# A change to a kernel

A Trainium2 kernel in Tile. Each change is traced through the code before it is run; then its result is given, and at the end why.

## The inputs

From the reference program:

~~~python
D_MODEL = 1024
BATCH = 1
SEQ = 1024
DEPTH = 2
CTX_LEN = 256
GRID_W = 64
ROPE_THETA = 10000.0
EPS = 1e-6
NEG_INF = -1e30
F32 = jnp.float32
ATTN_BLOCK = 128
MLA_HEADS = 4
MLA_Q_LORA = 256
MLA_KV_LORA = 256
MLA_NOPE = 128
MLA_ROPE = 64
MLA_V = 128
CMLP_GROUPS = 4
CMLP_GROUP_DIM = 128
CMLP_CHUNK = 128
CMLP_WIDTH = CMLP_GROUPS * CMLP_GROUP_DIM
RET_HEADS = 4
RET_QK = 64
RET_V = 128
RET_CHUNK = 128
RET_QK_W = RET_HEADS * RET_QK
RET_V_W = RET_HEADS * RET_V
SWA_Q_HEADS = 8
SWA_KV_HEADS = 2
SWA_HEAD_DIM = 64
SWA_WINDOW = 128
SWA_BLOCK = 128
SWA_Q_W = SWA_Q_HEADS * SWA_HEAD_DIM
SWA_KV_W = SWA_KV_HEADS * SWA_HEAD_DIM
FFN_HIDDEN = -(-8 * D_MODEL // (3 * 256)) * 256
AB_KV_WIDTH = MLA_KV_LORA + MLA_ROPE
AB_IN = AB_KV_WIDTH + MLA_Q_LORA + 2 * CMLP_WIDTH
AB_OUT = MLA_HEADS * MLA_V + CMLP_WIDTH
CD_KV_WIDTH = RET_QK_W + RET_V_W + 2 * SWA_KV_W
CD_IN = CD_KV_WIDTH + RET_QK_W + RET_V_W + SWA_Q_W
CD_OUT = RET_V_W + SWA_Q_W
N_EVEN = (DEPTH + 1) // 2
def setup_inputs(seed: int = 0) -> dict:
    key = jax.random.key(seed)
    ks = iter(jax.random.split(key, 32))
    D = D_MODEL
    def nrm(shape, s):
        return jax.random.normal(next(ks), shape, F32) * s
    decay_logit = jnp.asarray(np.log(2.0 ** (5 + np.arange(RET_HEADS)) - 1.0), dtype=F32)
    return dict(
        x=nrm((BATCH, SEQ, D), 1.0),
        c=nrm((BATCH, D), 1.0),
        ctx=nrm((BATCH, CTX_LEN, D), 1.0),
        c_ctx=nrm((D,), 1.0),
        ada_w=nrm((DEPTH, D, 6 * D), 0.5 * D ** -0.5),
        ada_b=nrm((DEPTH, 6 * D), 0.02),
        norm_mix=1.0 + nrm((DEPTH, D), 0.02),
        norm_ffn=1.0 + nrm((DEPTH, D), 0.02),
        norm_final=1.0 + nrm((D,), 0.02),
        ffn_in=nrm((DEPTH, D, 2 * FFN_HIDDEN), D ** -0.5),
        ffn_out=nrm((DEPTH, FFN_HIDDEN, D), FFN_HIDDEN ** -0.5),
        ab_in=nrm((N_EVEN, D, AB_IN), D ** -0.5),
        ab_out=nrm((N_EVEN, AB_OUT, D), AB_OUT ** -0.5),
        mla_q_norm=1.0 + nrm((N_EVEN, MLA_Q_LORA), 0.02),
        mla_kv_norm=1.0 + nrm((N_EVEN, MLA_KV_LORA), 0.02),
        mla_wq_b=nrm((N_EVEN, MLA_Q_LORA, MLA_HEADS * (MLA_NOPE + MLA_ROPE)), MLA_Q_LORA ** -0.5),
        mla_wkv_b=nrm((N_EVEN, MLA_KV_LORA, MLA_HEADS * (MLA_NOPE + MLA_V)), MLA_KV_LORA ** -0.5),
        cmlp_v_norm=1.0 + nrm((N_EVEN, CMLP_WIDTH), 0.02),
        cmlp_ws=nrm((N_EVEN, CMLP_GROUPS, CMLP_CHUNK, CMLP_CHUNK), CMLP_CHUNK ** -0.5),
        cmlp_bs=1.0 + nrm((N_EVEN, CMLP_GROUPS, CMLP_CHUNK), 0.02),
        cd_in=nrm((N_ODD, D, CD_IN), D ** -0.5),
        cd_out=nrm((N_ODD, CD_OUT, D), CD_OUT ** -0.5),
        ret_decay_fwd=decay_logit + nrm((N_ODD, RET_HEADS), 0.05),
        ret_decay_bwd=decay_logit + nrm((N_ODD, RET_HEADS), 0.05),
        ret_norm=1.0 + nrm((N_ODD, RET_V_W), 0.02),
        swa_sink=nrm((N_ODD, SWA_Q_HEADS), 0.5),
    )
def setup_inputs(seed=0):
    import zlib
    import numpy as np
    out = dict(_drawn_inputs(seed))
    spreads = {}
    factors = {'norm_mix': 7.396,
     'norm_ffn': 6.637,
     'norm_final': 3.012,
     'mla_q_norm': 8.0,
     'mla_kv_norm': 8.0,
     'mla_wq_b': 3.489,
     'cmlp_v_norm': 8.0,
     'cmlp_bs': 8.0,
     'ret_norm': 8.0,
     'swa_sink': 8.0}
    for name, (base, spread) in spreads.items():
        noise = np.random.default_rng([zlib.crc32(name.encode()), seed]).standard_normal(out[name].shape)
        drawn = base * np.exp(spread * noise) if base else spread * noise
        out[name] = jnp.asarray(drawn.astype(out[name].dtype))
    for name, factor in factors.items():
        out[name] = (out[name] * factor).astype(out[name].dtype)
    return out
~~~

## The kernel

This version passes the check below. Parts that the changes do not touch are left out, as marked.

~~~python
import math
from contextlib import ExitStack
import numpy as np
import concourse.bass as bass
import concourse.tile as tile
from concourse import mybir
from concourse.masks import make_identity
F32 = mybir.dt.float32
F32R = mybir.dt.float32r
BF16 = mybir.dt.bfloat16
AF = mybir.ActivationFunctionType
ALU = mybir.AluOpType
AX = mybir.AxisListType
PSUM = bass.MemoryType.PSUM
DRAM = bass.MemoryType.DRAM
P = 128
D = 1024
KB = D // P
SEQ = 1024
CTX = 256
HID = 2816
NJ = HID // P
EPS = 1e-6
NEG = -1e30
CH = [(0, 512), (512, 512), (1024, 256)]
MLA_SCALE = (128 + 64) ** -0.5
SWAP = [(i + 16) % 32 for i in range(32)]
SHIFT_M, SCALE_M, GATE_M, SHIFT_F, SCALE_F, GATE_F = range(6)
def f32(ap):
    return ap.bitcast(F32)
def dit(ctx, tc, A, out):
    nc = tc.nc
    es = ExitStack
    sy, ac, ve, po = nc.sync, nc.scalar, nc.vector, nc.gpsimd
    te = nc.tensor
    def pool(stack, name, bufs=1, space=None, side=None):
        kw = dict(name=name, bufs=bufs, reuse_waits="tile")
        if side is not None:
            kw["side"] = side
        if space is not None:
            kw["space"] = space
        if space == DRAM:
            kw.pop("reuse_waits")
        return stack.enter_context(tc.tile_pool(**kw))
    uid = [0]
    def T(p, shape, tag, dt=F32, bufs=None):
        uid[0] += 1
        kw = {} if bufs is None else dict(bufs=bufs)
        return p.tile(list(shape), dt, tag=tag, name=f"{tag}_{uid[0]}", **kw)
    cst = pool(ctx, "cst")
    t2p = [None]
    dram = pool(ctx, "dram", space=DRAM)
    act = pool(ctx, "act")
    sAda = es()
    pada = pool(sAda, "pada", side="right")
# ... lines 56 to 80 left out
    def split(hi, lo, src, heng="act", leng="dve"):
        if heng == "act":
            ac.activation(hi, src, AF.Identity)
        else:
            ve.tensor_copy(hi, src)
        if leng == "dve":
            ve.tensor_tensor(lo, src, f32(hi), op=ALU.subtract)
        else:
            po.tensor_tensor(lo, src, f32(hi), op=ALU.subtract)
# ... lines 90 to 99 left out
        if (l, typ) not in mods:
# ... lines 101 to 107 left out
    def ada_scale(l, typ, s, b0, b1):
        if typ in (SCALE_M, SCALE_F):
            g = col("nmix" if typ == SCALE_M else "nffn", 16)[:, l * KB + b0 : l * KB + b1]
            ve.scalar_tensor_tensor(s, s, 1.0, g.unsqueeze(2).to_broadcast(list(s.shape)), op0=ALU.add, op1=ALU.mult)
    def ada_block(l, typ, b, whichs):
        blk = typ * KB + b
        if (l, typ) not in parts:
            parts[l, typ] = T(cst, [P, KB, 2, 2], f"pt_{l}{typ}")
        for h in range(2):
            w = T(pada, [P, 512], "adaw", bufs=2)
            with tc.issue_after(mark[0]):
# ... lines 119 to 129 left out
        ve.tensor_tensor(s, s, ada_cols(l, typ, 0, KB).to_broadcast([P, KB, n]), op=ALU.add)
        ada_scale(l, typ, s, 0, KB)
    ada_pending = []
    mark = [None]
    def ada_bg(n):
        for _ in range(min(n, len(ada_pending))):
            ada_pending.pop(0)()
    def ada_queue(l, typ, whichs):
        for b in range(KB):
            ada_pending.append(lambda b=b: ada_block(l, typ, b, whichs))
        ada_pending.append(lambda: ada_finish(l, typ, len(whichs)))
    class Rms:
# ... lines 142 to 150 left out
        def add(self, src):
            n = self.n
            self.count += 1
            if self.ps is not None:
                sq = t2k()
                self.last = ac.activation(sq[:, :n], src, AF.Square).ins
                te.matmul(self.ps, ones, sq[:, :n], start=self.count == 1, stop=self.count == self.total)
                return
            if self.acc is None:
                self.acc = t2k("acc")
                self.last = ac.activation(self.acc[:, :n], src, AF.Square).ins
                return
            sq = t2k()
            self.last = ac.activation(sq[:, :n], src, AF.Square).ins
            if self.count > self.early:
                self.late.append(sq)
# ... lines 167 to 174 left out
                for i, t in enumerate(terms):
                    te.matmul(ps, ones, t[:, :n], start=i == 0, stop=i == len(terms) - 1)
            self.summed = True
        def finish(self, in_order=False):
            n = self.n
            if not self.summed:
                self.sums()
            ps = self.ps
            r0, t = t2k()[:, :n], t2k()[:, :n]
            with es() if in_order else tc.issue_after(self.last):
                pl = ac.preload_act_table_set("natural_log_exp_and_others").ins
            with es() if in_order else tc.issue_after(pl):
                ac.activation(r0, ps, AF.Ln, bias=self.e)
            ac.activation(r0, r0, AF.Exp, scale=-0.5)
            ac.activation(t, r0, AF.Square)
            ve.scalar_tensor_tensor(t, ps, self.e, t, op0=ALU.add, op1=ALU.mult)
            self.r = t2k("rstd")
            ve.scalar_tensor_tensor(self.r[:, :n], t, -3.0, r0, op0=ALU.add, op1=ALU.mult)
        def apply(self, src, a, b, hi, lo):
            n = self.n
            t = t2k()
            ve.scalar_tensor_tensor(t[:, :n], src, a, self.r[:, :n], op0=ALU.mult, op1=ALU.mult)
            if b is None:
                b = 0.0
                ac.activation(hi, t[:, :n], AF.Identity)
            else:
                ac.activation(hi, t[:, :n], AF.Identity, bias=b)
            ve.scalar_tensor_tensor(lo, t[:, :n], b, f32(hi), op0=ALU.add, op1=ALU.subtract)
    def act_tile(c, shape, dt=F32R):
        return T(act, shape, "a16" if CH[c][1] == 512 else "a8", dt, 4 if CH[c][1] == 512 else 2)
    def act_pair(c):
        n = CH[c][1]
        return act_tile(c, [P, 8, n]), act_tile(c, [P, 8, n])
    wpools = []
    wnext = [0]
# ... lines 210 to 223 stand in the diff
            mark[0] = dma_after(after, raw, src)
        hi = T(wp, [P, 1024], "wh", F32R, bufs=bufs)
        lo = T(wp, [P, 1024], "wl", F32R, bufs=bufs)
        split(hi, lo, raw, "act", leng)
        return hi, lo
    def mmk(ps, w, xp, n, order):
        for i, k in enumerate(order):
            ks = slice(k * P, k * P + P)
            mm3(ps[:, :n], w[0][:, ks], w[1][:, ks], xp[0][:, k], xp[1][:, k], i == 0, i == KB - 1)
    deferred = []
    def run_deferred():
        if deferred:
            deferred.pop(0)()
    LATE = [4, 5, 6, 7, 0, 1, 2, 3]
    def mm_blk(w, c, xn, pop=True, order=range(KB)):
        while c not in xn:
            run_deferred()
        ps = T(pp, [P, 512], "ps")
        mmk(ps, w, xn[c], CH[c][1], order)
        if pop:
            run_deferred()
        return ps[:, : CH[c][1]]
    ocd = [T(dram, [P, 8, n], f"oc{c}") for c, (_, n) in enumerate(CH)]
    psA = es()
    pp = pool(psA, "psA", bufs=8, space=PSUM)
    sA = es()
    bc_c = pool(sA, "pcc")
    cond["c"] = T(bc_c, [P, D], "cond_c")
    sB = es()
    t2_pool(sB, "t2a")
    pB = pool(sB, "pB")
    sX = es()
    px = pool(sX, "px0")
    xs = [T(px, [P, 8, n], f"xA{c}") for c, (o, n) in enumerate(CH)]
    def load_cond(key, name):
        sy.dma_start(cond[key], A[name])
        ac.activation(cond[key], cond[key], AF.Silu)
    def load_x(c):
        for h in range(4):
            src = A["ctxT"] if c == 2 else A["xT"][c]
            sy.dma_start(xs[c][:, 2 * h : 2 * h + 2], src[:, 2 * h : 2 * h + 2])
    def load_kslice(src, p_, bufs):
        raw = t2k()
        mark[0] = sy.dma_start(raw, src).ins
        w = T(p_, [P, 2, 512], "wk", F32R, bufs)
# ... lines 269 to 271 left out
    rm = [Rms(n, 1024, KB, KB) for _, n in CH]
    wu = []
    for typ in (SCALE_M, SHIFT_M):
        mod_tile(0, typ)
    MIX = (SCALE_M, SHIFT_M)
    stage = [act_tile(1, [P, 4, 1024], F32) for _ in range(2)]
    stage += [T(px, [P, 4, 1024], "stage")]
    stage += [act_tile(2, [P, 2, 1024], F32) for _ in range(2)]
    slots = [(t, i) for t in stage for i in range(t.shape[1])]
# ... lines 281 to 286 left out
        ve.tensor_tensor_reduce(jk, ada_slot(typ, b), cond[which], op0=ALU.mult, op1=ALU.add, scale=1.0, scalar=0.0,
                                accum_out=mods[0, typ][:, b, i : i + 1])
    def ada_done(typ, which, b0, b1):
        i = WI[which]
        m_ = mods[0, typ][:, b0:b1, i : i + 1]
        ve.tensor_tensor(m_, m_, ada_cols(0, typ, b0, b1), op=ALU.add)
        ada_scale(0, typ, m_, b0, b1)
# ... lines 294 to 298 left out
    def ada_start(q):
# ... lines 300 to 302 left out
        for typ in MIX:
            ada_done(typ, "x", 2 * q, 2 * q + 2)
        for b in (2 * q, 2 * q + 1):
            wu.append(load_kslice(A["w_u"][b], pB, 8))
# ... lines 307 to 361 left out
    for typ in MIX:
# ... lines 363 to 366 left out
    sX.close()
    for typ in (GATE_M, SCALE_F, SHIFT_F, GATE_F):
        ada_queue(0, typ, ["x", "c"])
    for typ in (SCALE_M, SHIFT_M):
        ada_queue(1, typ, ["x", "c"])
# ... lines 372 to 378 left out
    u = [T(pBv, [P, 4, n], f"u{c}") for c, (_, n) in enumerate(CH)]
# ... lines 380 to 391 left out
    wl8 = [[T(pB, [P, 1024], "wk", F32R, 8) for _ in range(2)] for _ in range(2)]
# ... lines 393 to 395 left out
    def v_mm(gi):
        c, tbs = G[gi]
        sst[gi] = T(pBv, [P, 4, 4], "ss", bufs=2)
# ... lines 399 to 409 left out
    def v_post(gi):
# ... lines 411 to 428 left out
        sy.dma_start(ocd[c][:, 4:8], u[c])
# ... lines 430 to 437 left out
    ada_bg(6)
    v_mm(0)
    ada_bg(6)
    v_mm(1)
    ada_bg(6)
# ... lines 443 to 450 left out
    sB.close()
    sD = es()
    pD = pool(sD, "pD")
    sC = es()
    t2_pool(sC, "t2c", acc=2, rstd=1)
    pwC = pool(sC, "pwC")
    wpools[:] = [(pwC, 4, 1)]
# ... lines 458 to 469 left out
    pC = pool(sC, "pC")
    lraw = [T(pC, [P, 2, 512], f"lraw{i}") for i in range(2)]
    kvn = [T(pC, [P, 2, 1280], f"kvn{i}", F32R) for i in range(2)]
    wl_ = {}
    lst = {}
    def lat_mm(lat, c):
        if c == 0 and lat:
            wl_[lat] = [load_w(A["w_lat"][lat * 2 + i]) for i in range(2 if lat < 2 else 1)]
        n = CH[c][1]
        if lat == 2:
            lst[lat, c] = mm_blk(wl_[2][0], c, xn)
            deferred.append(lambda: lat_post(lat, c))
            return
        raw = lraw[lat]
# ... lines 484 to 489 left out
        deferred.append(lambda: lat_post(lat, c))
# ... lines 491 to 499 left out
        raw, r = lst[lat, c]
# ... lines 501 to 509 left out
    for i, st in enumerate(steps):
        lat_mm(*st)
        if i == 3:
            with tc.issue_after(mark[0]):
                sy.dma_start(rC, A["ropeC"])
                sy.dma_start(rS, A["ropeS"])
        ada_bg(1)
    wkv = [load_w(A["w_kv"][k]) for k in range(2)]
    run_deferred()
    Kt, Vt = [], []
    for c, (o, n) in enumerate(CH):
        kk = act_tile(c, [P, 8, n])
        vv = act_tile(c, [P, n // 64, 512])
        Kt.append(kk)
        Vt.append(vv)
# ... lines 525 to 536 left out
    sC.close()
    psA.close()
    sE = es()
    psD = es()
    pps = pool(psD, "psS", bufs=2, space=PSUM)
    pp = pool(psD, "psD", bufs=2, space=PSUM)
# ... lines 543 to 584 left out
    def score(qc, h, s):
# ... lines 586 to 600 left out
        st = T(pE, [P, 4], "st", bufs=4)
        ve.tensor_reduce(st[:, 0:1], S[:, :w], axis=AX.X, op=ALU.max)
        ve.tensor_scalar(st[:, 1:2], st[:, 0:1], -MLA_SCALE, None, op0=ALU.mult)
        pt = T(pE, [P, 1280], "P", bufs=2)
# ... lines 605 to 608 left out
    def transp(qc, h, s):
        u_ = U[qc, h]
        nk = 2 if qc == 4 else 10
        if u_["pt"] is None:
            u_["pt"] = []
            for k0 in range(0, nk, 4):
                m = min(4, nk - k0)
                u_["pt"].append(T(pE, [P, m, 2, 256], "pt8" if m == 4 else "pt4", F32R, 3 if m == 4 else 2))
# ... lines 617 to 624 left out
    def pv(qc, h):
# ... lines 626 to 633 left out
        if h == 0:
            ocs[qc] = T(pE, [P, 4, 256], "oc", bufs=1)
        ac.activation(ocs[qc][:, h], ps[:, :256], AF.Identity)
        if h == 3:
            c, o = (2, 0) if qc == 4 else (qc // 2, (qc % 2) * 256)
            mark[0] = sy.dma_start(ocd[c][:, 0:4, o : o + 256], ocs[qc]).ins
        del U[qc, h]
    def load_act(c, srcd, order=range(8)):
        n = CH[c][1]
        hi, lo = act_pair(c)
        for b in order:
            raw = t2k()
            sy.dma_start(raw[:, :n], srcd[c][:, b])
            split(hi[:, b], lo[:, b], raw[:, :n])
        return hi, lo
    acts, wpre = {}, {}
    def prefetch_out():
        acts[0] = load_act(0, ocd, LATE)
# ... lines 652 to 660 left out
    for i, un in enumerate(units):
# ... lines 662 to 670 left out
        ada_bg(2 if i < 6 else 0)
# ... lines 672 to 675 left out
    psD.close()
    sE.close()
    sD.close()
    sA.close()
    def cut(hi, lo, src, bias=None):
        b = 0.0 if bias is None else bias
        ac.activation(hi, src, AF.Identity, bias=b)
        if bias is None:
            ve.tensor_tensor(lo, src, f32(hi), op=ALU.subtract)
        else:
            ve.scalar_tensor_tensor(lo, src, b, f32(hi), op0=ALU.add, op1=ALU.subtract)
# ... lines 687 to 689 left out
    class Halves:
        def __init__(self, p_, *tags, bufs=None):
            self.h = [T(p_, [P, 4, 512], t, F32, (bufs or PXB)[t]) for t in tags]
# ... lines 693 to 699 left out
    def halves(pX):
        return Halves(pX, "w1", "rx"), Halves(pX, "w1", "wo")
    NP = NJ // 2
    NB = -(-NP // 2)
    HI = {n: i for i, n in enumerate(("B11", "B21", "T2", "T3", "T1", "T4", "B22"))}
    SI = {n: i for i, n in enumerate(("S2", "S4", "S3", "S1"))}
    PROD = [("A11", "B11", 0, True, 0, 0), ("A12", "B21", 1, True, 0, 0), ("S2", "T2", 0, False, 0, 4), ("S3", "T3", 1, True, 1, 4),
            ("S1", "T1", 0, False, 1, 4), ("A22", "T4", 1, False, 0, 4), ("S4", "B22", 0, False, 1, 0)]
    STEPS = [(i, b) for i in range(7) for b in range(NB)]
    class Seven:
        def __init__(self, l, xs_, pX, pT, lead):
            self.l, self.x, self.t, self.pX, self.pT, self.lead = l, xs_, {}, pX, pT, lead
            sh = mods[l, SHIFT_F]
# ... lines 713 to 716 left out
            self.xr = [T(dram, [P, 8, 512], f"xr{l}{c}") for c in range(2)]
            self.hd = [T(dram, [P, 7, 2, 512], f"hd{l}{b}") for b in range(NB)]
            self.sd = [T(dram, [P, 4, 2, 512], f"sd{l}{b}") for b in range(NB)]
            self.W1, self.raws, self.pre, self.hid, self.wor, self.ready = {}, {}, {}, {}, {}, {}
            self.nraw, self.t2 = 0, {}
        def spill(self, c, m):
            sy.dma_start(self.xr[c][:, m], self.x[c][:, m])
        def t8(self, shape, dt=F32R):
            return T(self.pT, shape, "tx", dt, 4)
        def alloc(self, name):
# ... lines 727 to 731 left out
            return self.t8([P, 4, 512]), self.t8([P, 4, 512])
        def scaled(self, c, r, k):
            y = self.x[c][:, k]
            ve.scalar_tensor_tensor(y, y, mod(self.l, "x", SCALE_F, k), r.r, op0=ALU.mult, op1=ALU.mult)
        def parts(self, name, at, raws, bias=None):
# ... lines 737 to 774 left out
        def second(self, r, at, which=("T2", "T3", "T1", "T4", "B22"), early=False):
# ... lines 776 to 784 left out
        def raw8(self, shape):
            i = self.nraw % 3
            self.nraw += 1
            return T(self.pX, shape, "rx", F32, 1) if i == 2 else T(self.pA, shape, "raw", F32, 2)
# ... lines 789 to 793 left out
        def load_into(self, raw, j):
            for h in range(2):
                sy.dma_start(raw[:, 2 * h : 2 * h + 2].rearrange("p a n -> p (a n)"), A["w_fi"][self.l, j, h])
            return raw
        def load_fi(self, j):
            if j < NJ:
                self.raws[j] = self.load_into(self.raw8([P, 4, 512]), j)
        def pre_w(self, j, raw, w):
            sy.dma_start(raw, A["w_fi"][self.l, j, 0])
            cut(w[:, 0], w[:, 1], raw.rearrange("p (a n) -> p a n", a=2))
            self.W1[j] = w[:, 0], w[:, 1]
        def split_1(self, j):
            if self.lead <= j < NJ:
                w = T(self.pX, [P, 2, 2, 512], "w1", F32R, 2)
                cut(w[:, 0], w[:, 1], self.raws[j][:, 0:2])
# ... lines 809 to 813 left out
        def front_2(self, j):
            Y = T(pp, [P, 512], "ps")
            self.mm4(Y, self.W1.pop(j), 1, "B21", True, True)
            self.pre[j].append(Y)
        def front_s(self, j):
            s1 = t2k("g0")
            ac.activation(s1, self.pre[j][0], AF.Identity)
            self.pre[j].append(s1)
# ... lines 822 to 826 left out
        def hid_sums(self, p):
            (b11, b12), (b21, b22) = self.hid.pop(2 * p), self.hid.pop(2 * p + 1)
# ... lines 829 to 837 left out
        def wo_load(self, p):
            raw = self.wor[p] = T(self.pX, [P, 4, 512], "wo", F32, 1)
# ... lines 840 to 845 left out
        def wo_store(self, p):
            sy.dma_start(self.sd[p // 2][:, :, p % 2], self.wor.pop(p))
        def main(self, bl):
            outs_ = []
            bk = None
            for j in range(NJ):
                f = j + 2 if self.lead <= j + 2 < NJ else None
# ... lines 853 to 857 left out
                kb = j - NJ + 2
# ... lines 859 to 862 left out
                nx = Back(self, j + 1, self.raws.pop(j + 1)) if j + 1 < NJ else None
                if j:
                    bl = Block(self, j, bk)
# ... lines 866 to 877 left out
                if nx:
                    nx.part(4)
# ... lines 880 to 894 left out
                if nx:
                    nx.part(3)
# ... lines 897 to 906 left out
                if j % 2:
                    self.wo_store(j // 2)
                    outs_.append(self.hid_sums(j // 2))
                bk = nx
# ... lines 911 to 913 left out
        def load_b(self, k):
# ... lines 915 to 925 left out
            mark[0] = sy.dma_start(raw[:, 1, :n], self.hd[b][:, HI[h], :n]).ins
            return raw
        def split_b(self, k, raw):
# ... lines 929 to 932 left out
            else:
                hi, lo = self.t8([P, 2, 2, 512]), self.t8([P, 2, 2, 512])
            cut(hi[:, :, :n], lo[:, :, :n], raw[:, :, :n])
            self.ready[k] = hi, lo
        def out(self, x, last_cuts, added, ended, bg=None):
            bank = {}
            for k, (i, b) in enumerate(STEPS):
                a, h, bk, start, c, m0 = PROD[i]
# ... lines 941 to 944 left out
                if start and b == 0:
                    bank[bk] = [T(pp, [P, 512], "ps") for _ in range(4)]
                hi, lo = self.ready.pop(k)
                n = min(2, NP - 2 * b)
                lastb = b == NB - 1
                for s in last_cuts if lastb and i == 6 else [slice(0, 512)]:
                    for q, mi in [(q, mi) for mi in range(4) for q in range(n)] if lastb else [(q, mi) for q in range(n) for mi in range(4)]:
                        ms = slice(mi * P, mi * P + P)
                        ps = bank[bk][mi]
                        mm3(ps[:, s], hi[:, 0, q, ms], lo[:, 0, q, ms], hi[:, 1, q, s], lo[:, 1, q, s],
                            start and b == 0 and q == 0, lastb and q == n - 1, not start)
                        if lastb and q == n - 1:
                            m = m0 + mi
                            y = x[c][:, m, s]
                            ve.scalar_tensor_tensor(y, ps[:, s], mod(self.l, "x", GATE_F, m), y, op0=ALU.mult, op1=ALU.add)
# ... lines 960 to 962 left out
    class Back:
# ... lines 964 to 969 left out
        def part2(self):
            w = T(self.sv.pA2, [P, 2, 1, 512], "w2", F32R, 2)
            cut(w[:, 0], w[:, 1], self.raw[:, 3:4])
            self.w2 = w[:, 0], w[:, 1]
        def part(self, n):
            w = T(self.sv.pA2, [P, 2, 2, 512], "w34", F32R, 3)
            a = 0 if n == 3 else 2
            cut(w[:, 0], w[:, 1], self.raw[:, a : a + 2])
            setattr(self, f"w{n}", (w[:, 0], w[:, 1]))
    class Block:
        def __init__(self, sv, j, w):
            self.sv, self.j, self.w = sv, j, w
            self.X, self.g0 = sv.pre.pop(j)
# ... lines 983 to 988 left out
            self.Z = T(pp, [P, 512], "ps")
            self.sv.mm4(self.Z, self.w.w4, 0, "T3", True, True)
        def z7(self):
            self.h1 = t2k()
            ac.activation(self.h1, self.Z, AF.Identity)
        def m5(self):
            self.sv.mm4(self.X, self.w.w4, 1, "T1", False, True)
        def c22(self):
            ve.tensor_tensor(self.h1, self.X, self.h1, op=ALU.add)
        def m4(self):
            self.sv.mm4(self.Z, self.w.w2, 0, "T4", False, True)
        def c21(self):
            ve.tensor_tensor(self.h0, self.Z, self.h0, op=ALU.add)
        def gate0(self):
            ve.tensor_tensor(self.h0, self.h0, self.g0, op=ALU.mult)
        def m3(self):
            self.sv.mm4(self.X, self.w.w3, 1, "B22", False, True)
        def gate1(self):
            g1 = t2k("g0")
            ac.activation(g1, self.X, AF.Silu)
            ve.tensor_tensor(self.h1, self.h1, g1, op=ALU.mult)
            self.sv.hid[self.j] = self.h0, self.h1
    def seven_pools(stack, l):
        p_ = t2p[0] = pool(stack, f"pA{l}")
        t2n.update(t2k=7, g0=6)
        t2a.update(rstd="g0", acc="g0")
        return p_
    sAda.close()
    psE = es()
    pp = pool(psE, "psE", bufs=8, space=PSUM)
    sX = es()
    pX = pool(sX, "pX0", side="right")
    sA = es()
    pA = seven_pools(sA, 0)
    sC = es()
# ... lines 1024 to 1032 stand in the diff
        srcx = A["ctxT"] if c == 2 else A["xT"][c]
        for h in range(2):
            sy.dma_start(x[c][:, 4 * h : 4 * h + 4], srcx[:, 4 * h : 4 * h + 4])
    def which(c):
        return "c" if c == 2 else "x"
    class MixerOut:
        def __init__(self, l, wsrc, leng="pool"):
            self.l, self.wsrc, self.leng = l, wsrc, leng
            self.rm, self.xn, self.w = {}, {}, {}
        def load(self, m):
            self.w[m] = load_w(self.wsrc(m), self.leng)
        def block(self, m, c, acts):
            if c not in self.rm:
                self.rm[c] = Rms(CH[c][1], 1024)
            if m not in self.w:
                self.load(m)
            ps = mm_blk(self.w[m], c, acts, order=LATE)
            xm = x[c][:, m]
            ve.scalar_tensor_tensor(xm, ps, mod(self.l, which(c), GATE_M, m), xm, op0=ALU.mult, op1=ALU.add)
            self.rm[c].add(xm)
        def norm(self, c):
            norm_apply(self.xn, self.rm[c], x[c], c, self.l, SCALE_F, SHIFT_F)
        def sweep(self, cs, acts):
            for m in range(8):
                for c in cs:
                    self.block(m, c, acts)
            self.w = {}
    def norm_apply(xn, r, xc, c, l, sc, sh):
        def later():
            r.finish()
            pair = act_pair(c)
            for b in range(KB):
                r.apply(xc[:, b], mod(l, which(c), sc, b), mod(l, which(c), sh, b), pair[0][:, b], pair[1][:, b])
            xn[c] = pair
# ... lines 1067 to 1128 stand in the diff
    sL = es()
    pC = pool(sL, "pC0")
    sv.pA = pA
    couts = [T(pp, [P, 512], "ps") for _ in range(4)]
    def ctx_load(j, what):
        if what == "fi":
            t = act_tile(0, [P, 2, 2, 1024])
            dst = [((t[:, 0, i], t[:, 1, i]), A["w_fi"][0, j, i]) for i in range(2)]
# ... lines 1137 to 1143 stand in the diff
            for k in range(KB):
                ks = slice(k * P, k * P + P)
                mm3(ps[:, i * CTX : i * CTX + CTX], hi[:, ks], lo[:, ks], xn[2][0][:, k], xn[2][1][:, k], k == 0, k == KB - 1)
        g = t2k()
        ac.activation(g[:, :CTX], ps[:, :CTX], AF.Silu)
        ve.tensor_tensor(g[:, :CTX], g[:, :CTX], ps[:, CTX:], op=ALU.mult)
        h = T(pC, [P, 2, CTX], "ch", F32R, 2)
        cut(h[:, 0], h[:, 1], g[:, :CTX])
        chid[j] = h
    def ctx_out(j):
        hi, lo = cw.pop(("fo", j))[0]
        h = chid.pop(j)
        for m in range(KB):
            ms = slice(m * P, m * P + P)
            ps = couts[m // 2][:, m % 2 * CTX : m % 2 * CTX + CTX]
            mm3(ps, hi[:, ms], lo[:, ms], h[:, 0], h[:, 1], j == 0 and m % 2 == 0, j == NJ - 1, True)
# ... lines 1160 to 1168 stand in the diff
        if j + 2 < NJ:
            ctx_load(j + 2, "fi")
        if j:
            ctx_out(j - 1)
        if j == 1:
            mo.rm[1].finish()
        if 2 <= j < 6:
            sv.t1_raw(mo.rm[1], j - 2)
# ... lines 1177 to 1183 stand in the diff
                sv.load_fi(1)
        if j == NJ - 4:
            sv.pre_w(0, T(pC, [P, 1024], "cr", F32, 3), sv.t8([P, 2, 2, 512]))
        if j >= NJ - 2:
            k = j - NJ + 3
            sv.pre_w(k, T(pC, [P, 1024], "cr", F32, 3), sv.t8([P, 2, 2, 512]))
    sv.second(None, None, ("T2",), True)
    ctx_out(NJ - 1)
    ada_bg(1000)
    sL.close()
    sC.close()
    sM = es()
    sM.enter_context(tc.manual_schedule())
    for j in range(3):
        sv.front_1(j)
        sv.front_2(j)
    sW = es()
    pW = sv.pA2 = pool(sW, "pW0")
    bk = Back(sv, 0, sv.raws.pop(0))
    sv.second(None, None, ("T3",), True)
    bk.part2()
    for i in range(4):
        bk.comb(i)
    d = T(pW, [P, 8, CTX], "w34", F32, 3)
    for m in range(KB):
        ac.activation(d[:, m], couts[m // 2][:, m % 2 * CTX : m % 2 * CTX + CTX], AF.Identity, scale=mod(0, "c", GATE_F, m))
# ... lines 1210 to 1220 stand in the diff
    sv.front_3(1)
    sv.front_s(2)
    bl.u1()
    def at0(name, k):
        if (name, k) == ("T4", 0):
            bl.m5()
        if (name, k) == ("T4", 2):
            sv.front_3(2)
            bl.z7()
        if (name, k) == ("B22", 0):
            bl.m4()
        if (name, k) == ("B22", 1):
            bl.c22()
    sv.second(None, at0, ("T4", "B22"), True)
    sv.load_fi(3)
    sv.main(bl)
    sM.close()
    sW.close()
    sB0 = es()
    pxB = pool(sB0, "pxB")
    x = [T(pxB, [P, 8, 512], f"xb{c}") for c in range(2)]
    for c in range(2):
        sy.dma_start(x[c], sv.xr[c])
    xd = [T(dram, [P, 8, 512], f"xd{c}") for c in range(2)]
    rm1, xn1 = {}, {}
    rm1[0] = Rms(512, 1024, KB, 2)
    rm1[1] = Rms(512, 1024, KB, 3)
    for c in range(2):
        rm1[c].eng = ve
    zd = {nm: T(dram, [P, k, 1280], f"z{nm}") for nm, k in (("rk", 2), ("rq", 2), ("rg", 4), ("rv", 4))}
    cdw = [("sk", 0), ("sv", 0), ("rk", 0), ("rk", 1), ("sq", 0), ("sq", 1), ("sq", 2), ("sq", 3), ("rq", 0), ("rq", 1)]
    cdw += [("rv", 0), ("rv", 1), ("rv", 2), ("rv", 3), ("rg", 0), ("rg", 1), ("rg", 2), ("rg", 3)]
    pend = []
    def sk_split(raw, o, n):
        for kv, (a, b) in enumerate(((slice(0, 64), slice(64, P)), (slice(64, P), slice(0, 64)))):
            hi, lo = (kst[kv][t][:, o : o + n] for t in range(2))
            ac.activation(hi[a], raw[a], AF.Identity)
            ac.activation(hi[b], raw[a], AF.Identity)
            ve.tensor_tensor(lo[a], raw[a], f32(hi[a]), op=ALU.subtract)
            ve.tensor_tensor(lo[b], raw[a], f32(hi[a]), op=ALU.subtract)
    def sv_tr(raw, o, n):
        ps = T(pp, [P, 512], "ps")
        nt = n // P
        for t in range(nt):
            te.transpose(ps[:, t * P : t * P + P], raw[:, t * P : t * P + P], ident)
        pv_ = ps[:, :n].rearrange("p (t k d) -> p t k d", t=nt, k=2)
        d = svt[:, o // P : o // P + nt]
        split(d[:, :, :, 0], d[:, :, :, 1], pv_)
    def cd_epi(kind, m):
        def epi(_, c, ps):
            o, n = CH[c]
            if kind == "sq":
                raw = sqT[:, m, o : o + n]
            else:
                raw = t2k()[:, :n]
            ac.activation(raw, ps, AF.Identity)
            while pend:
                pend.pop()()
            if kind not in ("sv", "rv", "rg") and c < 2:
                rope(raw, o, n)
            if kind in ("rk", "rq", "rv", "rg"):
                (ac if kind == "rg" else sy).dma_start(zd[kind][:, m, o : o + n], raw)
            elif kind == "sk":
                pend.append(lambda: sk_split(raw, o, n))
            elif kind == "sv":
                deferred.append(lambda: sv_tr(raw, o, n))
# ... lines 1287 to 1293 stand in the diff
        m_ = mod_tile(1, typ)
        ve.tensor_tensor_reduce(adc[:, 1], w, adc[:, 0], op0=ALU.mult, op1=ALU.add, scale=1.0, scalar=0.0,
                                accum_out=m_[:, b, 0:1])
        if b == KB - 1:
            m_ = m_[:, :, 0:1]
            ve.tensor_tensor(m_, m_, ada_cols(1, typ, 0, KB), op=ALU.add)
            ada_scale(1, typ, m_, 0, KB)
    wt = {}
    def pre_cd(wi):
        raw = T(pX, [P, 1024], "wo", F32, 1)
        sy.dma_start(raw, A["w_cd"][wi])
        w = T(pX, [P, 2, 1024], "w1", F32R, 2)
        cut(w[:, 0], w[:, 1], raw)
        wt[wi] = w[:, 0], w[:, 1]
    def bg0(i, b):
        if (i, b) == (1, 0):
            t = [T(pX, [P, 8, CTX], "w1", F32, 2) for _ in range(2)]
            sy.dma_start(t[0], xc0)
            sy.dma_start(t[1], dc0)
            ve.tensor_tensor(t[0], t[0], t[1], op=ALU.add)
            r = rm1[2] = Rms(CTX, 1024)
            r.eng = ve
            for k in range(KB):
                r.add(t[0][:, k])
            x.append(t[0])
# ... lines 1319 to 1329 stand in the diff
        if i in (1, 5):
            rm1[0].add(x[0][:, m])
        if i in (4, 6):
            rm1[1].add(x[1][:, m])
        if i in (5, 6) and m % 4 == 3:
            sy.dma_start(xd[c][:, m - 3 : m + 1], x[c][:, m - 3 : m + 1])
        if i in (1, 4) and m % 4 == 3:
            sy.dma_start(xd[c][:, m - 3 : m + 1], x[c][:, m - 3 : m + 1])
    def cd_blk(wi, c):
        epis[wi](0, c, mm_blk(wt[wi], c, xn1, False))
    def ended0(i, s):
        if i in (5, 6):
            c = i - 5
            if c:
                cd_blk(10, 2)
            norm_apply(xn1, rm1[c], x[c], c, 1, SCALE_M, SHIFT_M)
            run_deferred()
    sv.out(x, [slice(0, 512)], added0, ended0, bg0)
    xn = xn1
    for wi, c in ((10, 0), (11, 2), (11, 0)):
        cd_blk(wi, c)
    t2p[0] = pT
    t2n["tx"] = 4
    t2a["t2k"] = "tx"
    for wi in (10, 11):
        cd_blk(wi, 1)
    sB0.close()
    sA.close()
    sT.close()
    sX.close()
    sL = es()
    pwA = pool(sL, "pwA")
    SC = 64 ** -0.5
    sG = es()
    pG = pool(sG, "pG")
# ... lines 1365 to 1367 left out
    sH = es()
    pwB = pool(sH, "pwB2")
# ... lines 1370 to 1373 left out
    wpools[:] = [(pwA, 2, 1), (pwB, 2, 1)]
    wnext[0] = 0
    wh_ = {wi: load_w(A["w_cd"][wi]) for wi in (12, 13, 0)}
    sy.dma_start(rC, A["ropeC"])
    rl = sy.dma_start(rS, A["ropeS"]).ins
    wh_[1] = load_w(A["w_cd"][1])
    rl = mark[0]
    for wi in (12, 13, 0, 1, 4, 5, 6, 7, 2, 3):
        w = wh_[wi] if wi in wh_ else load_w(A["w_cd"][wi], after=rl)
        for c in [0, 1, 2] if wi < 4 or wi > 11 else [0]:
            epis[wi](0, c, mm_blk(w, c, xn))
    sH.close()
    psE.close()
    wpools[:] = [(pwA, 2, 1)]
    psI = es()
    pps = pool(psI, "psSw", bufs=2, space=PSUM)
    pp = pool(psI, "psI", bufs=4, space=PSUM)
    sI = es()
# ... lines 1392 to 1424 left out
    def piece(wi, c, load):
        def go():
            if load:
                wcur[0] = load_w(A["w_cd"][wi])
# ... lines 1429 to 1434 left out
    pieces.append(piece(14, 0, True))
# ... lines 1436 to 1439 left out
    def swa_q(i):
# ... lines 1441 to 1443 left out
        for e, (a, b) in enumerate(((slice(0, 64), slice(64, P)), (slice(64, P), slice(0, 64)))):
            src = sqT[a, :, tk]
            ac.activation(qv[a, :, e], src, AF.Identity)
            ve.tensor_tensor(qv[b, :, e], src, f32(qv[a, :, e]), op=ALU.subtract)
# ... lines 1448 to 1451 left out
    def swa_score(i, hp):
# ... lines 1453 to 1456 left out
        sm = T(pI, [P, 2, 640], "sm", bufs=3)
        st = T(pI, [P, 6, 2], "sst", bufs=4)
# ... lines 1459 to 1478 left out
    def swa_tr(i, hp):
        lo, hi = blocks(i)
        nk = hi - lo + 3
        sm = U.pop((i, hp))
        pts = []
        for k0 in range(0, nk, 2):
# ... lines 1485 to 1491 left out
            pts.append(pt)
        V[i, hp] = pts
    def swa_pv(i, hp):
# ... lines 1495 to 1497 left out
        pts = V.pop((i, hp))
# ... lines 1499 to 1503 left out
        bt = T(pI, [P, 256], "bt", bufs=2)
        ac.activation(bt[64:P], acc[64:P, :256], AF.Identity)
        if hp == 0:
            osw[i] = T(pI, [P, 4, P], "osw", bufs=2)
        ve.tensor_tensor(osw[i][0:64, hp], acc[0:64, 0:P], bt[64:P, 0:P], op=ALU.add)
        ve.tensor_tensor(osw[i][64:P, hp], acc[0:64, P:256], bt[64:P, P:256], op=ALU.add)
        if hp == 3:
            (ac if i == 7 else sy).dma_start(ocd[i // 4][:, 4:8, (i % 4) * P : (i % 4) * P + P], osw.pop(i))
# ... lines 1512 to 1529 left out
    sI.close()
    psI.close()
    sG.close()
    psJ = es()
    pp = pool(psJ, "psJ", bufs=8, space=PSUM)
    sF = es()
    sX = es()
    pX = pool(sX, "pX", side="right")
    x = list(halves(pX))
    t2_pool(sF, "t2j", t2k=5)
    sJ = es()
# ... lines 1541 to 1543 left out
    rkc = T(pJ, [P, 2, CTX], "rkc")
# ... lines 1545 to 1558 left out
    def rg_piece(m):
        ac.activation(sg[:, m, :512], mm_blk(load_w(A["w_cd"][14 + m]), 0, xn), AF.Identity)
# ... lines 1561 to 1569 left out
    def st_a(tb):
        rv = T(pJ, [P, 4, P], "rvp", bufs=2)
        with tc.high_priority():
            last_rv[0] = sy.dma_start(rv, zd["rv"][:, :, tb * P : tb * P + P]).ins
        ps = T(pp, [P, 512], "ps")
        for m in range(2):
            src = rk[:, m, tb * P : tb * P + P] if tb < 8 else rkc[:, m, (tb - 8) * P : (tb - 7) * P]
            te.transpose(ps[:, m * P : m * P + P], src, ident)
        kd = T(pJ, [P, 4, 2, 64], "kd", bufs=4)
# ... lines 1579 to 1608 left out
    def st_b(tb):
# ... lines 1610 to 1614 left out
        if tb >= 8:
            Us[tb] = T(pJ, [P, 4, P], "us", bufs=2)
# ... lines 1617 to 1622 left out
    def scan(dst, prev, uu, half):
        for h in range(4):
            ve.scalar_tensor_tensor(dst[half, h], prev[half, h], cdc[half, h : h + 1], uu[half, h], op0=ALU.mult, op1=ALU.add)
    ats = {}
    dmv = dm.rearrange("p (a e) q -> p a e q", e=2)
    def att(c):
        tk = slice(c * P, c * P + P)
        at = T(pJ, [P, 512], "at", bufs=2)
        atv = at.rearrange("p (a e q) -> p a e q", a=2, e=2)
        pse = [T(pp, [P, 512], "ps") for _ in range(2)]
# ... lines 1633 to 1661 left out
    acts = {}
    def act_late(c):
        acts[c] = act_pair(c)
        for b in range(4, 8):
            raw = t2k()
            sy.dma_start(raw, ocd[c][:, b])
            split(acts[c][0][:, b], acts[c][1][:, b], raw, "act", "pool")
    act_late(0)
    mo = MixerOut(1, lambda m: A["w_cdo"][m], "dve")
    ys, rs = {}, {}
    def y_mm(c):
        tk = slice(c * P, c * P + P)
        qc_ = T(pJ, [P, 4, P], "qcat", bufs=2)
# ... lines 1675 to 1683 left out
        y = T(pJ, [P, 512], "kd", bufs=4)
# ... lines 1685 to 1689 left out
    def y_post(c):
# ... lines 1691 to 1698 left out
        hi, lo = acts[c // 4]
# ... lines 1700 to 1702 left out
    for i in range(8 + 3):
# ... lines 1704 to 1709 left out
        for _ in range(2 if i < 2 else 1):
            if scans:
                scans.pop(0)()
# ... lines 1713 to 1719 left out
        if i > 6:
            mo.block(m, 0, acts)
            m += 1
    for m in range(m, KB):
        mo.block(m, 0, acts)
    mo.w = {}
    sJ.close()
    sT = es()
    pT = pool(sT, "pT", side="right")
    pwB = pool(sF, "pwB3")
    wpools[:] = [(pwA, 2, 1), (pwB, 2, 2)]
    wnext[0] = 0
    mo.leng = "dve"
    mo.load(0)
    for h in range(4):
        sy.dma_start(x[1][:, 2 * h : 2 * h + 2], xd[1][:, 2 * h : 2 * h + 2])
    mo.load(1)
    LEAD = 5
    sv = Seven(1, x, pX, pT, LEAD)
    for m in range(KB):
        sv.spill(0, m)
    def first():
        mo.rm[0].finish()
        sv.first(mo.rm[0])
    deferred.append(first)
    mo.rm[1] = Rms(512, 1024, KB, 2)
    mo.rm[1].eng = ve
    for m in range(KB):
        mo.block(m, 1, acts)
        sv.spill(1, m)
        if m < LEAD:
            sv.pre_w(m, T(pwB, [P, 1024], "fr", F32, 2), sv.t8([P, 2, 2, 512]) if m else act_tile(2, [P, 2, 2, 512]))
        if m == 0:
            bk = Back(sv, 0, sv.load_into(act_tile(2, [P, 4, 512], F32), 0))
    sM = es()
    sM.enter_context(tc.manual_schedule())
    sv.front_1(0)
    mo.rm[1].sums()
    for j in range(LEAD):
        if j:
            sv.front_1(j)
        sv.front_2(j)
    sF.close()
    sL.close()
    sA = es()
    sv.pA = sv.pA2 = seven_pools(sA, 1)
    sv.load_fi(1)
    sv.load_fi(2)
    sv.front_s(0)
    bk.part2()
# ... lines 1770 to 1777 stand in the diff
            ("T2", 3): [lambda: sv.front_3(2), lambda: sv.front_s(3)], ("T3", 0): [lambda: sv.front_3(3), bl.m6],
            ("T3", 2): [lambda: sv.front_s(4)], ("T1", 0): [lambda: sv.front_3(4), bl.m7, bl.u1], ("T4", 0): [bl.m5],
            ("T4", 2): [bl.z7], ("B22", 0): [bl.m4], ("B22", 1): [bl.c22]}
    def at(name, k):
        for f_ in plan.get((name, k), ()):
            f_()
    sv.second(mo.rm[1], at)
    sv.load_fi(3)
    sv.main(bl)
    sM.close()
    rm1 = {0: Rms(512, 1024, KB, 3)}
    cuts = [slice(0, 256), slice(256, 512)]
    for c in range(2):
        x[c] = act_tile(0, [P, 8, 512], F32)
        sy.dma_start(x[c], sv.xr[c])
    def done1(c, s, r):
        n = r.n
        r.finish()
        for b in range(KB):
            y = x[c][:, b, s]
            ve.scalar_tensor_tensor(y, y, col("nfin", 8)[:, b : b + 1], r.r[:, :n], op0=ALU.mult, op1=ALU.mult)
            if b % 2:
                sy.dma_start(out[c, :, b - 1 : b + 1, s], x[c][:, b - 1 : b + 1, s])
    def added1(i, c, m, s):
        if i in (1, 5):
            rm1[0].add(x[0][:, m])
        if i == 4:
            for q_ in range(2):
                rm1[1, q_].add(x[1][:, m, cuts[q_]])
        if i == 6:
            rm1[1, s.start // 256].add(x[1][:, m, s])
    def ended1(i, s):
        if i == 3:
            for q_ in range(2):
                rm1[1, q_] = Rms(256, 1024, KB, 3)
# ... lines 1813 to 1817 left out
    sA.close()
    sT.close()
    sX.close()
    psJ.close()
COL_OFFSETS = {}
def layout(inp):
    f = lambda a: np.ascontiguousarray(np.asarray(a, dtype=np.float32))
    I = {k: np.asarray(v) for k, v in inp.items()}
# ... lines 1826 to 1835 left out
    R["ctxT"] = f(I["ctx"][0].reshape(CTX, KB, P).transpose(2, 1, 0))
# ... lines 1837 to 1840 left out
    def addcol(name, v):
        v = np.asarray(v).reshape(-1, P).T
        COL_OFFSETS[name] = sum(a.shape[1] for a in colv)
        colv.append(v)
# ... lines 1845 to 1867 left out
    R["w_fi"] = f(np.stack([blk(I["ffn_in"][l]).reshape(2, NJ, P, 1024).transpose(1, 0, 2, 3) for l in range(2)]))
    R["w_fo"] = f(I["ffn_out"].reshape(2, NJ, P, 1024))
# ... lines 1870 to 1897 left out
    fi = np.concatenate([np.arange(16), np.arange(16), np.arange(16, 32), np.arange(16, 32)])
    sg = np.where(np.arange(64) % 32 < 16, -1.0, 1.0).astype(np.float32)
    R["ropeC"] = f(np.tile(cs[:, fi].T, (2, 1)))
    R["ropeS"] = f(np.tile((sn[:, fi] * sg).T, (2, 1)))
    return R
def kernel(**inputs):
# ... lines 1904 to 1907 left out
    aps = {
        n: nc.dram_tensor(f"in_{n}_dram", a.shape, mybir.dt.from_np(a.dtype), kind="ExternalInput").ap()
        for n, a in arrays.items()
# ... lines 1911 to 1915 left out
    r = run_bass_kernel_spmd(nc, [{f"in_{n}_dram": a for n, a in arrays.items()}], core_ids=[0])
    y = np.asarray(r.results[0]["out_dram"])
    return np.ascontiguousarray(y.transpose(0, 3, 2, 1).reshape(1, SEQ, D))
~~~

## The check

Each version is built for the chip and then run in the instruction-level simulator with its race detector on. The run must end, and the outputs must be finite and agree with the reference within bounds. A version can fail by a data race, a semaphore race, a deadlock, NaN or inf, wrong values, a read of memory that it has not written, or a refusal by the build. The simulator fills memory that was never written with NaN and refuses most reads of bytes that still belong to an earlier tile. Tile gives a tile its slot at its first write; tiles of one tag take their slots in the order in which the code first writes them, while other ready work may be reordered; a deadlock over slots is found when the kernel is built.

## Change 1, to the kernel above

~~~diff
--- before.py
+++ after.py
@@ -210,14 +210,10 @@
     def dma_after(ins, dst, src):
         with tc.issue_after(ins):
             return sy.dma_start(dst, src).ins
-    halves_ = [None, 0]
-    def raw_half():
-        halves_[1] ^= 1
-        return halves_[0][:, halves_[1]]
     def load_w(src, leng="pool", after=None):
         wp, bufs, rb = wpools[wnext[0] % len(wpools)]
         wnext[0] += 1
-        raw = T(wp, [P, 1024], "raw", bufs=rb) if rb else raw_half()
+        raw = T(wp, [P, 1024], "raw", bufs=rb)
         if after is None:
             mark[0] = sy.dma_start(raw, src).ins
         else:
@@ -1024,9 +1020,10 @@
     pada = pool(sC, "pada0")
     cond["x"] = T(pada, [P, D], "cond_x0")
     cond["c"] = T(pada, [P, D], "cond_c0")
+    sT = es()
+    pT = pool(sT, "pT0", side="right")
     sL = es()
     pwA = pool(sL, "pwA0")
-    wpools[:] = [(pwA, 4, 2)]
     x = dict(enumerate(halves(pX)))
     x[2] = T(pA, [P, 8, CTX], "raw", F32, 2)
     def load_x_res(c):
@@ -1067,62 +1064,54 @@
         deferred.append(later)
     mo = MixerOut(0, lambda m: A["w_abo"][m])
     mo.w.update(wpre)
+    sv = Seven(0, x, pX, pT, 3)
+    xc0 = T(dram, [P, 8, CTX], "xc0")
+    dc0 = T(dram, [P, 8, CTX], "dc0")
+    cw, chid = {}, {}
+    def part8(t, src, raw):
+        mark[0] = sy.dma_start(raw, src).ins
+        cut(t[0], t[1], raw)
+        return t
+    def load8(src):
+        t = sv.t8([P, 2, 1024])
+        return part8((t[:, 0], t[:, 1]), src, T(pwA, [P, 1024], "raw", F32, 4))
+    def load_m(m):
+        mo.w[m] = load8(mo.wsrc(m % KB))
     for m in (2, 3):
-        mo.load(m)
+        load_m(m)
+    acts[2] = load_act(2, ocd, LATE)
     load_x_res(0)
-    acts[2] = load_act(2, ocd)
     for m in (4, 5):
-        mo.load(m)
+        load_m(m)
     load_x_res(2)
     for key, name in (("x", "c"), ("c", "c_ctx")):
         sy.dma_start(cond[key], A[name])
         ac.activation(cond[key], cond[key], AF.Silu)
-    sv = Seven(0, x, pX, None, 3)
-    xc0 = T(dram, [P, 8, CTX], "xc0")
-    dc0 = T(dram, [P, 8, CTX], "dc0")
     for m in range(KB):
-        mo.block(m, 0, acts)
-        if m + 2 < KB:
-            for m_ in (m + 2, m + 3):
-                if m_ < KB and m_ not in mo.w:
-                    mo.load(m_)
+        for c in (0, 2):
+            mo.block(m, c, acts)
+        sv.spill(0, m)
+        if m > 1:
+            load_m(m + 4)
+        if m == 3:
+            acts[1] = load_act(1, ocd, LATE)
         if m == 4:
-            acts[1] = load_act(1, ocd)
-    mo.w = {m: load_w(mo.wsrc(m), "dve") for m in range(2)}
-    load_x_res(1)
-    for m in range(KB):
-        sv.spill(0, m)
+            load_x_res(1)
+    sy.dma_start(xc0, x[2])
+    mo.w = {m - KB: w for m, w in mo.w.items() if m >= KB}
     def first0():
         mo.rm[0].finish()
         sv.first(mo.rm[0])
     deferred.append(first0)
-    for m in range(KB):
-        mo.block(m, 2, acts)
-        ada_bg(m % 2)
-    sL.close()
-    sT = es()
-    pT = sv.pT = pool(sT, "pT0", side="right")
-    sL = es()
-    pwB = pool(sL, "pwB0")
-    wpools[:] = [(pwB, 2, 0)]
-    halves_[0] = T(pA, [P, 2, 1024], "raw", F32, 2)
-    mo.w = {m: load_w(mo.wsrc(m), "dve") for m in range(2)}
-    sy.dma_start(xc0, x[2])
     mo.norm(2)
     mo.rm[1] = Rms(512, 1024, KB, 2)
-    cw, chid = {}, {}
-    def ctx_part(dst, src, raw):
-        mark[0] = sy.dma_start(raw, src).ins
-        cut(dst[0], dst[1], raw)
-        return dst
     for m in range(KB):
         mo.block(m, 1, acts)
         sv.spill(1, m)
-        ada_bg(1)
+        if m + 4 < KB:
+            mo.w[m + 4] = load8(mo.wsrc(m + 4))
         if m in (5, 6):
-            t = sv.t8([P, 2, 1024])
-            cw.setdefault(("fi", 0), []).append(
-                ctx_part((t[:, 0], t[:, 1]), A["w_fi"][0, 0, m - 5], raw_half()))
+            cw.setdefault(("fi", 0), []).append(load8(A["w_fi"][0, 0, m - 5]))
     mo.w = {}
     xn = mo.xn
     sL.close()
@@ -1137,7 +1126,7 @@
         else:
             t = sv.t8([P, 2, 1024])
             dst = [((t[:, 0], t[:, 1]), A["w_fo"][0, j])]
-        cw[what, j] = [ctx_part(d, src, T(pC, [P, 1024], "cr", F32, 3)) for d, src in dst]
+        cw[what, j] = [part8(d, src, T(pC, [P, 1024], "cr", F32, 3)) for d, src in dst]
     def ctx_in(j):
         ps = T(pp, [P, 512], "ps")
         for i, (hi, lo) in enumerate(cw.pop(("fi", j))):
@@ -1160,9 +1149,7 @@
     while 2 not in xn:
         run_deferred()
     ctx_load(1, "fi")
-    ada_bg(1000)
-    for typ in (GATE_M, SCALE_F, GATE_F):
-        ada_queue(1, typ, ["x"])
+    ada_queue(1, GATE_M, ["x"])
     for j in range(NJ):
         ctx_in(j)
         ctx_load(j, "fo")
@@ -1177,7 +1164,7 @@
             sv.t3_raw(j - 2)
         if 6 <= j < 10:
             sv.t24_raw(j - 6)
-        ada_bg(1 + (j % 4 == 1))
+        ada_bg(1 + (j % 3 == 1))
         if j == 10:
             with tc.issue_after(mark[0]):
                 sv.load_fi(0)
@@ -1210,11 +1197,11 @@
     sy.dma_start(dc0, d)
     sv.load_fi(2)
     sv.front_s(0)
+    bk.part(4)
     bk.part(3)
     sv.front_3(0)
     bl = Block(sv, 0, bk)
     sv.front_s(1)
-    bk.part(4)
     sv.second(None, None, ("T1",), True)
     bl.m6()
     bl.m7()
@@ -1287,7 +1274,7 @@
         return epi
     epis = [cd_epi(*w) for w in cdw]
     adc = T(pX, [P, 2, 1024], "wo", F32, 1)
-    ada_tail = [(SHIFT_F, b) for b in range(KB)]
+    ada_tail = [(typ, b) for typ in (SCALE_F, SHIFT_F, GATE_F) for b in range(KB)]
     def ada_one(typ, b):
         w = T(pX, [P, 2, 1024], "w1", F32, 2)[:, 0]
         sy.dma_start(w.rearrange("p (h n) -> p h n", h=2), A["ada"][1, typ * KB + b].rearrange("h p n -> p h n"))
@@ -1319,11 +1306,13 @@
         if (i, b) == (2, 1):
             norm_apply(xn1, rm1[2], x[2], 2, 1, SCALE_M, SHIFT_M)
             run_deferred()
-        if (i, b) == (2, 3):
+        if (i, b) == (2, 2):
             sy.dma_start(adc[:, 0], A["c"])
             ac.activation(adc[:, 0], adc[:, 0], AF.Silu)
-        if (i, b) > (2, 3) and b % 2 and ada_tail:
-            ada_one(*ada_tail.pop(0))
+        if (i, b) >= (2, 3):
+            for _ in range(1 + (b == NB - 1)):
+                if ada_tail:
+                    ada_one(*ada_tail.pop(0))
         if i == 6 and b in (1, 3):
             pre_cd(10 + b // 2)
     def added0(i, c, m, s):
@@ -1770,8 +1759,8 @@
     for i in range(4):
         bk.comb(i)
     mo.rm[1].finish(True)
+    bk.part(4)
     bk.part(3)
-    bk.part(4)
     sv.front_3(0)
     bl = Block(sv, 0, bk)
     plan = {("T2", 0): [lambda: sv.front_s(1)], ("T2", 1): [lambda: sv.front_3(1), lambda: sv.front_s(2)],
~~~

### Trace

1. Hunks in order.
- `raw_half`/`halves_` removed; `load_w` always allocates "raw".
- `pT0` (tag "tx", 4 slots, right side) opens before `pwA0`; the wpools entry (pwA,4,2) goes.
- First mixer: `load8`/`load_m` put weights in "tx" with raws in `pwA` "raw" x4; c=0 and c=2 share one sweep; spill moves into it; `acts[1]` loads at m==3 and x[1] at m==4; keys 8..11 become 0..3; `pwB0` goes; the c=1 sweep loads m+4 and ctx "fi" 0 by `load8`.
- `ctx_part` becomes `part8`.
- Adaptive work: `ada_bg` calls in the mixer and one flush go; only (1, GATE_M) is queued; the rate changes.
- `bk.part(4)` moves before `bk.part(3)` in layer 0 and layer 1 (tag "w34", 3 slots).
- `ada_tail` takes three types, `adc` is loaded at (2,2), and `ada_one` runs more often.

2. Does any `load_w` still reach a dropped or closed pool? `MixerOut.block` calls `self.load(m)` only when m is missing. The sweep starts with wpre plus 2,3,4,5. The old code loaded only from 2 on, so wpre covers 0 and 1. At m=2 `load_m(6)` runs, at m=3 `load_m(7)`, at m=4..7 keys 8..11. Block 6 and block 7 find their keys. The comprehension leaves 0,1,2,3. In the c=1 sweep m=0 loads 4 and m=3 loads 7. No miss occurs, and `load_w` stays unused there.

3. "tx" slots. Loads 2,3,4,5 fill all four. `load_m(6)` comes after both block(2,0) and block(2,2), the only readers of tile 2, so its slot frees without depending on the new tile. The same holds at m=7: load 11 takes tile 7's slot, since tiles 8, 9, 10 hold the other three. In the c=1 sweep, load 4 follows block(0,1); load 7 follows block(3,1). At m=5 the first fi part takes tile 4's slot, at m=6 the second takes tile 5's. `ctx_load(0,"fo")` then has tiles 6 and 7 freed by the sweep. No cycle forms.

4. Shapes of the weights. `t8([P,2,1024])` is 8 KiB; `part8` cuts into `t[0]`, `t[1]`, each [P,1024] F32R, with ACT writing hi and DVE writing lo from an F32 SBUF raw. `mmk` indexes w[0][:, ks] up to 1024. `ctx_in` unpacks (hi, lo) from a list of tuples and `ctx_out` takes `[0]`; both match what `part8` returns. `m % KB` maps 8..11 to 0..3.

5. Space. The old peak here was pT 32 KiB plus pwB wh and wl 2x4 KiB each = 48 KiB beside pA, pX and pada0. The new sum is 32 + raw 4x4 = 48 KiB. The pA "raw" slots stay at two through x[2]. Stack order: right side is pX0 then pT0, closed sT then sX; left side closes sL then sC. Both nest.

6. Activation slots, "a16" x4 and "a8" x2. `acts[0]` and `acts[1]` fill a16. `first0` runs in block(0,1), after the last read of `acts[0]`. Formerly it ran with pT None, so `first` cannot need "tx". `acts[2]` fills a8; `norm(2)` takes its pair from the deferred call in block(1,1), after the merged sweep ended all reads of `acts[2]`.
   Could wpre sit in a8? Then block(0,2) would need `acts[2]`, whose slots wait on wpre's own reader, a cycle the separate c=2 sweep did not have. Lines 652 to 660, which place wpre, are left out, so this stays open. In a16 it would close: `acts[1]` is loaded at m==3, after blocks 0 and 1 on both chunks.

7. Reads before writes in the merged sweep. x[0] and x[2] are loaded by `load_x_res(0)` and `(2)` before the loop; x[1] at m==4, before the c=1 sweep. `spill(0,m)` reads x[0][:,m] after the gate add of block(m,0) and before `first0` could scale it. `xc0` is stored after all eight c=2 blocks. All of these are pool tiles whose hazards are tracked.

8. Rms tiles. Two accumulators are now live together in "g0" (6 slots): acc0 and acc2. Block(0,1) runs `first0` inside `mm_blk`, giving rstd0, then acc1; block(1,1) gives rstd2. That is at most five. PSUM: each deferred finish takes a sum bank beside the block's bank, well inside 8.

9. Adaptive queue. 54 items are queued at first: 36 of layer 0, then 18 of layer 1. The printed calls take 18 in the latent phase, one per latent step and 12 in the attention. The old code also read the layer 0 GATE_M values with no `ada_bg` between, and built `Seven(0)` from `mods[l, SHIFT_F]`, so those were ready already. Were layer 0 SCALE_F and GATE_F too? SCALE_F precedes SHIFT_F in the queue. GATE_F is first read at `d`, after `ada_bg(1000)`. Layer 1's SCALE_M, SHIFT_M and GATE_M are done by then too, before sC closes with cond and pada.

10. Tail count. NP=11, NB=6. Needed: 24 calls. From (2,3): 1+1+2 = 4; i=3 and i=4 give 7 each, 18; i=5 gives 5 through b=4, then the 24th at (5,5). Capacity is 32. `adc` ("wo", one slot) is last read at (5,5); `pre_cd(10)` asks for "wo" at (6,1). The "w1" tiles alternate; x[2], one of them, is last read by `norm_apply` at (2,1), run at once, before the first `ada_one` at (2,3). Silu at (2,2) precedes the first read of adc[:,0].

11. Values of the tail. On b==7 it adds the columns, and `ada_scale` acts for SCALE_F and skips the others. The shape [P,8,1] broadcasts from nffn. The written column is 0; a queue for ["x"] alone also fills one column, so readers of "x" agree. `Seven(1)`, and all reads of layer 1 SCALE_F and GATE_F, come after `sv.out`.

12. Part order. In layer 0 the "w34" tiles are now d, w4, w3; three slots, so neither part waits on a Block under the manual schedule. The combs precede both, `part(4)` reads raw[:,2:4], `part(3)` raw[:,0:2], and no printed line between rewrites them. In `main`, w4' takes the third slot and w3' the one w4 leaves after `m5`, before `m3`. Layer 1 has the same order, with the third slot still free. This lowers the chance of a stall.

13. Weighing. No printed line yields a fault. The riskiest new access is `load_m(m+4)` rewriting a "tx" slot, closed by both `mo.block(m, c, acts)` calls preceding it. The placement of wpre is the remaining doubt, and it would show as a deadlock. The forecast is a pass.

Verdict before the run: it passes the check (chance of passing: 82 in 100).

### Result

The version passed the check. It also gave the right result on a Trainium2 chip.

## Why change 1 passed

A near version deadlocked:

~~~text
DeadlockException: Deadlock detected!
Tile wo_1894_12676 (needed by I-12677, InstDMACopy from kernel.py::1289) is waiting for a slot of tag 'wo' of pool 'pX0' (bufs=1); all of that tag's slots are held by wo_1710_11332.
Tile a8_2036_13889 (needed by I-13890, InstDMACopy from kernel.py::1409) is waiting for a slot of tag 'a8' of pool 'act' (bufs=2); all of that tag's slots are held by a8_1767_11772, a8_1768_11773.
If the tiles on a line above must be live at the same time, raise bufs= for their tag or give some of them another tag.
  line 1900, in kernel: with tile.TileContext(nc) as tc:
~~~

From that version to this one:

~~~diff
--- before.py
+++ after.py
@@ -1082,5 +1082,6 @@
     acts[2] = load_act(2, ocd, LATE)
     load_x_res(0)
-    load_m(4)
+    for m in (4, 5):
+        load_m(m)
     load_x_res(2)
     for key, name in (("x", "c"), ("c", "c_ctx")):
@@ -1091,5 +1092,6 @@
             mo.block(m, c, acts)
         sv.spill(0, m)
-        load_m(m + 5)
+        if m > 1:
+            load_m(m + 4)
         if m == 3:
             acts[1] = load_act(1, ocd, LATE)
@@ -1107,6 +1109,6 @@
         mo.block(m, 1, acts)
         sv.spill(1, m)
-        if m + 5 < KB:
-            mo.w[m + 5] = load8(mo.wsrc(m + 5))
+        if m + 4 < KB:
+            mo.w[m + 4] = load8(mo.wsrc(m + 4))
         if m in (5, 6):
             cw.setdefault(("fi", 0), []).append(load8(A["w_fi"][0, 0, m - 5]))
@@ -1148,4 +1150,5 @@
         run_deferred()
     ctx_load(1, "fi")
+    ada_queue(1, GATE_M, ["x"])
     for j in range(NJ):
         ctx_in(j)
@@ -1162,6 +1165,5 @@
         if 6 <= j < 10:
             sv.t24_raw(j - 6)
-        if j < NJ - 5:
-            ada_bg(1)
+        ada_bg(1 + (j % 3 == 1))
         if j == 10:
             with tc.issue_after(mark[0]):
@@ -1273,5 +1275,5 @@
     epis = [cd_epi(*w) for w in cdw]
     adc = T(pX, [P, 2, 1024], "wo", F32, 1)
-    ada_tail = [(typ, b) for typ in (GATE_M, SCALE_F, SHIFT_F, GATE_F) for b in range(KB)]
+    ada_tail = [(typ, b) for typ in (SCALE_F, SHIFT_F, GATE_F) for b in range(KB)]
     def ada_one(typ, b):
         w = T(pX, [P, 2, 1024], "w1", F32, 2)[:, 0]
~~~

The change could most easily have broken at the one-slot tag "wo". `adc` holds it until the last `ada_one`, and `pre_cd(10)` at (6,1) needs it for `raw`. The passing line is `for typ in (SCALE_F, SHIFT_F, GATE_F)`: 24 blocks. From (2,3), i=2 takes 1+1+2 = 4, i=3 and i=4 take 7 each (18), and i=5 reaches the 24th at b=5. So `adc` is read for the last time before (6,1).

The near version had GATE_M in the tail too: 32 blocks. Through i=5 it did 25, and through (6,1) it did 27, so five blocks still read `adc` when `pre_cd(10)` asked for "wo". Those blocks also allocate "w1" after `pre_cd`'s "w1" tile, whose `cut` needs the blocked `raw`. That closes the cycle. The message says so: wo_1894_12676 waits, wo_1710_11332 holds. Counting lines puts the waiting copy at `sy.dma_start(raw, A["w_cd"][wi])`. The "a8" line is likely a consequence.

`ada_queue(1, GATE_M, ["x"])` now does GATE_M earlier, in the ctx loop.

The deciding rule, from the message and the builder's slot order: a one-slot tile must have its last reader before the next tile of its tag is needed if that reader would otherwise wait behind work that needs the next tile, as the blocks of the near version did behind `pre_cd`'s "w1" tile.

The trace in hindsight. Step 10 decided it. Its counts (24 calls, 18 after i=4, the 24th at (5,5), capacity 32) recount correctly, and it names `pre_cd(10)` at (6,1). It treats capacity as a bound, though the limit before that request is 27, but 24 is under both.

Step 9 is false in "18 in the latent phase": the three `ada_bg(6)` calls surround `v_mm(0)` and `v_mm(1)`, before `sB.close()` and the `lat_mm` loop. Nothing depends on it.

Step 6 left wpre's slots open; the pass settles that no cycle formed. Step 2 inferred wpre's keys from the old loop. Step 10 assumed one `bg` call per step, from left-out lines.

Step 13 ranked the "tx" reload riskiest; the near run points at "wo".

To carry over. When work is moved into a later paced queue, count how many items run before the next tile of a one-slot tag is requested, and compare that with the items that still read the current holder; total capacity over the whole loop is the wrong bound.
